# A change to a kernel

A Trainium2 kernel in Tile. Each change is traced through the code before it is run; then its result is given, and at the end why.

## The reference

~~~python
import math
import jax, jax.numpy as jnp
from jax import lax
import numpy as np
D_MODEL = 1024
BATCH = 1
SEQ = 2048
DEPTH = 1
GLA_HEADS = 4
GLA_DK = 64
GLA_DV = 128
GLA_QK_WIDTH = GLA_HEADS * GLA_DK
GLA_WIDTH = GLA_HEADS * GLA_DV
GATE_RANK = 16
GATE_NORMALIZER = 16.0
CHUNK = 64
CONV_WIDTH = D_MODEL // 2
CONV_GROUPS = 8
CONV_K = 3
MIX_WIDTH = GLA_WIDTH + CONV_WIDTH
D_FF = int(math.ceil(8 * D_MODEL / 3 / 256) * 256)
NORM_EPS = 1e-6
COL_Q = GLA_QK_WIDTH
COL_K = GLA_QK_WIDTH
COL_V = GLA_WIDTH
COL_G = GLA_WIDTH
COL_A = GATE_RANK
COL_CB = CONV_WIDTH
COL_CC = CONV_WIDTH
COL_CH = CONV_WIDTH
IN_COLS = COL_Q + COL_K + COL_V + COL_G + COL_A + COL_CB + COL_CC + COL_CH
kernel_name = "hymba_gla_shortconv_block"
def rmsnorm(x, g):
    xf = x.astype(jnp.float32)
    y = xf * lax.rsqrt(jnp.mean(xf * xf, axis=-1, keepdims=True) + NORM_EPS)
    return (y * g.astype(jnp.float32)).astype(x.dtype)
def gla_chunked(q, k, v, log_a):
    bsz, seq, heads, dk = q.shape
    dv = v.shape[-1]
    n_chunks = seq // CHUNK
    def to_chunks(t):
        return t.astype(jnp.float32).reshape(bsz, n_chunks, CHUNK, heads, t.shape[-1]).transpose(1, 0, 3, 2, 4)
    q, k, v, log_a = to_chunks(q), to_chunks(k), to_chunks(v), to_chunks(log_a)
    b = jnp.cumsum(log_a, axis=-2)
    b_last = b[..., -1:, :]
    q_i = q * jnp.exp(b)
    k_i = k * jnp.exp(-b)
    k_s = k * jnp.exp(b_last - b)
    causal = jnp.tril(jnp.ones((CHUNK, CHUNK), dtype=bool))
    scores = jnp.einsum('nbhck,nbhsk->nbhcs', q_i, k_i)
    scores = jnp.where(causal, scores, 0.0)
    o_intra = jnp.einsum('nbhcs,nbhsv->nbhcv', scores, v)
    chunk_kv = jnp.einsum('nbhsk,nbhsv->nbhkv', k_s, v)
    chunk_decay = jnp.exp(b_last[..., 0, :])
    def step(state, inp):
        dec, kv_c = inp
        return dec[..., None] * state + kv_c, state
    state0 = jnp.zeros((bsz, heads, dk, dv), jnp.float32)
    _, state_prev = lax.scan(step, state0, (chunk_decay, chunk_kv))
    o_inter = jnp.einsum('nbhck,nbhkv->nbhcv', q_i, state_prev)
    o = o_intra + o_inter
    return o.transpose(1, 0, 3, 2, 4).reshape(bsz, seq, heads, dv)
def causal_depthwise_conv(u, w):
    seq = u.shape[1]
    u_pad = jnp.pad(u, ((0, 0), (CONV_K - 1, 0), (0, 0)))
    y = w[0] * u_pad[:, 0:seq]
    for j in range(1, CONV_K):
        y = y + w[j] * u_pad[:, j:j + seq]
    return y
def setup_inputs(seed: int = 0) -> dict:
    key = jax.random.key(seed)
    ks = jax.random.split(key, 16)
    f32 = jnp.float32
    n = lambda k, shape, scale: (jax.random.normal(k, shape, f32) * scale)
    return {
        "x": n(ks[0], (BATCH, SEQ, D_MODEL), 1.0),
        "norm1_g": 1.0 + n(ks[1], (DEPTH, D_MODEL), 0.02),
        "w_in": n(ks[2], (DEPTH, D_MODEL, IN_COLS), D_MODEL ** -0.5),
        "w_gate_up": n(ks[3], (DEPTH, GATE_RANK, GLA_QK_WIDTH), GATE_RANK ** -0.5),
        "b_gate": n(ks[4], (DEPTH, GLA_QK_WIDTH), 0.01),
        "gla_norm_g": 1.0 + n(ks[5], (DEPTH, GLA_DV), 0.02),
        "conv_w": n(ks[6], (DEPTH, CONV_K, CONV_WIDTH), CONV_K ** -0.5),
        "w_out": n(ks[7], (DEPTH, MIX_WIDTH, D_MODEL), MIX_WIDTH ** -0.5),
        "norm2_g": 1.0 + n(ks[8], (DEPTH, D_MODEL), 0.02),
        "w_ffn_gate": n(ks[9], (DEPTH, D_MODEL, D_FF), D_MODEL ** -0.5),
        "w_ffn_up": n(ks[10], (DEPTH, D_MODEL, D_FF), D_MODEL ** -0.5),
        "w_ffn_down": n(ks[11], (DEPTH, D_FF, D_MODEL), D_FF ** -0.5),
        "norm_f_g": 1.0 + n(ks[12], (D_MODEL,), 0.02),
    }
def reference(x, norm1_g, w_in, w_gate_up, b_gate, gla_norm_g, conv_w, w_out,
              norm2_g, w_ffn_gate, w_ffn_up, w_ffn_down, norm_f_g):
    bsz, seq, _ = x.shape
    splits = np.cumsum([COL_Q, COL_K, COL_V, COL_G, COL_A, COL_CB, COL_CC])
    for l in range(DEPTH):
        h = rmsnorm(x, norm1_g[l])
        proj = h @ w_in[l]
        p_q, p_k, p_v, p_g, p_a, c_b, c_c, c_h = jnp.split(proj, splits, axis=-1)
        q = p_q.reshape(bsz, seq, GLA_HEADS, GLA_DK) * (GLA_DK ** -0.5)
        k = p_k.reshape(bsz, seq, GLA_HEADS, GLA_DK)
        v = p_v.reshape(bsz, seq, GLA_HEADS, GLA_DV)
        gate_logits = (p_a @ w_gate_up[l] + b_gate[l]).astype(jnp.float32)
        log_a = (jax.nn.log_sigmoid(gate_logits) / GATE_NORMALIZER).reshape(bsz, seq, GLA_HEADS, GLA_DK)
        o = gla_chunked(q, k, v, log_a)
        o = rmsnorm(o, gla_norm_g[l]).astype(x.dtype)
        o = o * jax.nn.silu(p_g.reshape(bsz, seq, GLA_HEADS, GLA_DV))
        o_gla = o.reshape(bsz, seq, GLA_WIDTH)
        u = c_c * c_h
        o_conv = c_b * causal_depthwise_conv(u, conv_w[l])
        mixed = jnp.concatenate([o_gla, o_conv], axis=-1) @ w_out[l]
        x = x + mixed
        h2 = rmsnorm(x, norm2_g[l])
        ffn = (jax.nn.silu(h2 @ w_ffn_gate[l]) * (h2 @ w_ffn_up[l])) @ w_ffn_down[l]
        x = x + ffn
    return rmsnorm(x, norm_f_g)
_drawn_inputs = setup_inputs
def setup_inputs(seed=0):
    import zlib
    import numpy as np
    out = dict(_drawn_inputs(seed))
    spreads = {}
    factors = {'b_gate': 8.0, 'gla_norm_g': 6.834, 'norm2_g': 4.98, 'norm_f_g': 2.887}
    for name, (base, spread) in spreads.items():
        noise = np.random.default_rng([zlib.crc32(name.encode()), seed]).standard_normal(out[name].shape)
        drawn = base * np.exp(spread * noise) if base else spread * noise
        out[name] = __import__('jax').numpy.asarray(drawn.astype(out[name].dtype))
    for name, factor in factors.items():
        out[name] = (out[name] * factor).astype(out[name].dtype)
    return out
~~~

## The kernel

This version passes the check below. Parts that the changes do not touch are left out, as marked.

~~~python
from contextlib import ExitStack, contextmanager
from collections import deque
from itertools import chain
import concourse.bass as bass
import concourse.tile as tile
from concourse import mybir
from concourse._compat import with_exitstack
from concourse.masks import make_identity
F32 = mybir.dt.float32
F32R = mybir.dt.float32r
U32 = mybir.dt.uint32
I32 = mybir.dt.int32
AF = mybir.ActivationFunctionType
ALU = mybir.AluOpType
PSUM = bass.MemoryType.PSUM
DRAM = bass.MemoryType.DRAM
P = 128
D = 1024
SEQ = 2048
PB = 512
NB = SEQ // PB
KD = D // P
PT = PB // P
HEADS = 4
DFF = 2816
NF = DFF // P
GROUPS = (0, 2, 5, 8)
LAST_GROUP = GROUPS[-1]
EARLY = 7
EPS = 1e-6
PRODUCTS = [
# ... lines 32 to 34 left out
LATER = ("B21", "T3", "B22", "T4")
WHOLE = ("T3", "B22", "T4")
C_G1, C_G2, C_GF, C_BG, C_GN, C_CW = 0, 8, 16, 24, 26, 27
N_SMALL = 39
@with_exitstack
def tile_hymba_block(ctx, tc, x, xt, win, wa, wgu, wout, wffn, wdown, wdown_first, small, out):
    nc = tc.nc
    act, dve, pool, pe = nc.scalar, nc.vector, nc.gpsimd, nc.tensor
    def pool_of(name, bufs, **kw):
        return ctx.enter_context(tc.tile_pool(name=name, bufs=bufs, **kw))
    const = pool_of("const", 1)
    opp = pool_of("opp", 28)
    rawp = pool_of("rawp", 2)
    wqp = pool_of("wqp", 4)
    tp = pool_of("tp", 9)
    tiny = pool_of("tiny", 2)
    ps = pool_of("ps", 8, space=PSUM)
    dram = pool_of("dram", 1, space=DRAM)
    mixing = ExitStack()
    mixer = mixing.enter_context(tc.tile_pool(name="mixer", bufs=1))
    mtiny = mixing.enter_context(tc.tile_pool(name="mtiny", bufs=2))
    bx = [mixing.enter_context(tc.tile_pool(name="bx", bufs=11)), None]
    ident = const.tile([P, P], F32, name="ident")
    make_identity(nc, ident)
    ones = const.tile([P, P], F32, name="ones")
    dve.memset(ones[:], 1.0)
    mask = mixer.tile([P, 2, P], F32, name="mask")
    dve.memset(mask[:], 1.0)
    pool.affine_select(
        out=mask[:], in_=mask[:], compare_op=ALU.is_ge, fill=0.0, base=0,
        pattern=[[0, 2], [1, P]], channel_multiplier=-1,
    )
    one_t = ones[:, 0:1]
    eps = const.tile([P, 1], F32, name="eps")
    dve.memset(eps[:], EPS)
    sml = const.tile([P, N_SMALL], F32, name="sml")
    nc.sync.dma_start(sml[:], small)
    wgu_sb = mixer.tile([96, 256], F32R, name="wgu_sb")
    wa_sb = mixer.tile([P, 23 * 32], F32R, name="wa_sb")
    dve.memset(wa_sb[:].bitcast(F32), 0.0)
    scores = mixer.tile([P, HEADS, P], F32, name="scores")
    dve.memset(scores[:], 0.0)
    carry = mixer.tile([P, HEADS, P], F32, name="carry")
    state = [mixer.tile([P, P], F32, name=f"state{i}") for i in range(2)]
    halo = mixer.tile([P, 4, 2], F32, name="halo")
    dve.memset(halo[:], 0.0)
    def scratch(name, n):
        return [
            [dram.tile([P, PB], F32, name=f"{name}{b}_{i}") for i in range(n)] for b in range(NB)
        ]
    def made_ahead(name, n):
        return dram.tile([P, PB] if n in WHOLE else [P, 2, PB], F32, name=name)
    s_kq, s_d, s_v, s_g = scratch("sk", 4), scratch("sd", 2), scratch("sv", 4), scratch("sg", 4)
    s_x1 = scratch("sx", KD)
    s_mix = [[dram.tile([P, 2, PB], F32, name=f"sm{b}_{k}") for k in range(4)] for b in range(NB)]
    s_gla = [dram.tile([P, HEADS, 2, PB], F32, name=f"sgla{b}") for b in range(NB)]
    s_act = [
        [
            {
                n: made_ahead(f"sa{half}_{m}_{n}", n)
                for n in ("B11", "B12", "B21", "B22", "T1", "T2", "T3", "T4")
            }
            for m in range(NF // 2)
        ]
        for half in range(2)
    ]
    s_h2 = {n: [dram.tile([P, PB], F32, name=f"sf{n}_{k}") for k in range(4)] for n in LATER}
# ... lines 102 to 107 left out
    def col(c):
        return sml[:, c : c + 1]
    def bank(name="mm"):
        return ps.tile([P, PB], F32, name=name, tag="mm")
    def tt(name):
        return tp.tile([P, PB], F32, name=name, tag="t")
    def bt(name, shape=(P, PB)):
        return bx[0].tile(list(shape), F32, name=name, tag="b")
    def load(dst, src):
        return nc.sync.dma_start(dst, src)
    def store(dst, src):
        return nc.sync.dma_start(dst, src)
    last_hi, last_lo, raw_loads = [], [], []
    last_out = []
    second_weights, unit_splits, unsplit = [], [], []
    @contextmanager
    def behind(marks):
        with ExitStack() as stack:
            for m in marks:
                stack.enter_context(tc.issue_after(m.ins))
            yield
    def split(src, hi, lo):
        last_hi[:] = [act.activation(hi, src, AF.Copy)]
        last_lo[:] = [dve.tensor_tensor(lo, src, hi.bitcast(F32), ALU.subtract)]
        return last_lo[0]
    def rsqrt(y, v, l, y0):
        act.activation(l, v, AF.Ln)
        e = act.activation(y0, l, AF.Exp, scale=-0.5)
        newton(y, v, l, y0)
        return e
    def newton(y, v, l, y0):
        dve.tensor_tensor(l, y0, y0, ALU.mult)
        dve.scalar_tensor_tensor(l, l, -0.5, v, ALU.mult, ALU.mult)
        dve.scalar_tensor_tensor(y, l, 1.5, y0, ALU.add, ALU.mult)
    def column_rstd(ssq, n, rb=None):
        rb = ssq if rb is None else rb
        tot = bank("tot")
        pe.matmul(tot[:], ones[:], ssq[:], start=True, stop=True)
        finish_rstd(rb, tot, n)
        return rb
    def position_rstd(n, *sums, into=()):
        s, rb = bank("rs"), bank("rb_ps")
        tot, v, l = [s[:, i * PT : (i + 1) * PT] for i in range(3)]
        y = tiny.tile([P, PT], F32, name="py", tag="py")[:]
# ... lines 152 to 163 left out
        for dst in (rb, *into):
# ... lines 165 to 167 left out
    def rsqrt_by_exponent(v, l, y):
        li = l.bitcast(I32)
        dve.tensor_scalar(li, v.bitcast(I32), 1, None, ALU.arith_shift_right)
        dve.tensor_scalar(y.bitcast(I32), li, -1, 0x5F3759DF, ALU.mult, ALU.add)
        for _ in range(3):
            dve.tensor_tensor(l, v, y, ALU.mult)
            dve.scalar_tensor_tensor(l, l, -0.5, y, ALU.mult, ALU.mult)
            dve.scalar_tensor_tensor(y, l, 1.5, y, ALU.add, ALU.mult)
    last_rep = []
    def finish_rstd(v, tot, n, rb=None):
        l, y0 = bt("l"), bt("y0")
        act.activation(l[:], tot[:], AF.Ln, bias=eps[:], scale=1.0 / n)
        act.activation(y0[:], l[:], AF.Exp, scale=-0.5)
        dve.tensor_scalar(v[:], tot[:], 1.0 / n, EPS, ALU.mult, ALU.add)
        newton((v if rb is None else rb)[:], v[:], l[:], y0[:])
    background = []
    pace, ahead, hurry = [0], [], []
    def step():
        while background:
            try:
                next(background[0])
                return
            except StopIteration:
                background.pop(0)
    def tick():
        pace[0] += 1
        if pace[0] % 2 == 0 or hurry:
            step()
        elif ahead and pace[0] % 4 == 1:
            next(ahead[0], None)
    def in_turn(one, *others):
        for other in others:
            for _ in other:
                yield
                if next(one, True) is None:
                    yield
        yield from one
    def unhurried():
        hurry.clear()
        yield
    def pause(n):
        for _ in range(n):
            yield
    def drain_background(until=lambda: False):
        while background and not until():
            step()
    def split_op(src):
        o = opp.tile([P, 2, PB], F32R, name="op", tag="op")
        split(src, o[:, 0, :], o[:, 1, :])
        return o
    def no_operands():
        return {b: [] for _, b in PRODUCTS}
    def combine(src, g, rb, put):
        order = [kj for k in range(4) for kj in ((k, 0), (k, 1), (k + 4, 1), (k + 4, 0))]
        ahead = deque()
        def fetch():
            if order:
                k, j = order.pop(0)
                h = bt("h")
                load(h[:], src(k, j))
                ahead.append((k, j, h))
        def quad():
            k, j, h = ahead.popleft()
            fetch()
            return scaled(col(g + k), rb[j], h)
# ... lines 233 to 257 left out
    def build_first(quad, w):
        ops = {b: [] for _, b in PRODUCTS}
# ... lines 260 to 262 left out
        def weight(n, i, *marks):
            with ExitStack() as stack:
                for m in (last_exp[0], *marks):
                    stack.enter_context(tc.issue_after(m.ins))
                w[n] = weight_quarter(first_raw[0][:, i, :])
        weight("A11", 0, last_copy[0])
        los.append(last_lo[0])
        for j in range(2):
            for r in range(2):
                o[r, j] = bank()
            for k in range(KD):
# ... lines 274 to 277 left out
                x = opp.tile([P, 2, PB], F32R, name="op", tag="op")
# ... lines 279 to 296 left out
        def differences(wanted):
            for n, y, a, b in (
                ("T1", (0, 0), (0, 1), (0, 0)), ("T2", (0, 0), (4, 1), (0, 0)),
                ("T3", (0, 1), (4, 1), (0, 1)), ("T4", (0, 0), (4, 0), (0, 0)),
            ):
                for k in range(4 if n in wanted else 0):
                    yy, aa, bb = [h[k + dk, j] for dk, j in (y, a, b)]
                    with tc.issue_after(los[-1].ins):
                        dve.tensor_tensor(yy[:], aa[:], bb[:], ALU.subtract)
                    o = opp.tile([P, 2, PB], F32R, name="op", tag="op")
                    ops[n].append(o)
                    if n == "T4":
                        unsplit.append((yy, o))
                    else:
                        with behind(second_weights):
                            split(yy[:], o[:, 0, :], o[:, 1, :])
        return ops, [(r, j, o[r, j], True) for j in range(2) for r in range(2)], differences
    def plain_unit(src, ops, differences):
        raw = raw_weights(src)
        us, columns = [], (("B11", "B21"), ("B12", "B22"))
        w = [weight_quarter(raw[:, i, :]) for i in (0, 1, 3, 2)]
        second_weights[:] = last_hi + last_lo
        differences(("T1", "T2", "T3"))
        for r in range(2):
            for j in range(2):
                o = bank()
                for i, n in enumerate(columns[j]):
                    for k in range(4):
                        product_step(o, w[2 * r + i], ops[n], k, i == 0)
                    tick()
                us.append((r, j, settled(o, True), False))
        return us
    halves = []
    def weight_quarter(src):
        n = src.shape[-1]
        if halves:
            h = halves.pop()
        else:
            h = wqp.tile([P, 2, PB], F32R, name="wq", tag="wq")
            if n == PB // 2:
                halves.append(h[:, :, n:])
            h = h[:, :, 0:n]
        split(src, h[:, 0, :], h[:, 1, :])
        return h
    def raw_weights(src):
        n = src.shape[-1]
        raw = rawp.tile([P, 4 * PB], F32, name="raw", tag="raw")[:, 0 : 4 * n]
        raw = raw.rearrange("p (a n) -> p a n", a=4)
        raw_loads.append(load(raw, src))
        return raw
    def unit_weights(src, raw=None):
        raw = raw_weights(src) if raw is None else raw
        n = src.shape[-1]
        a11, a12, a22, a21 = [raw[:, i, :] for i in range(4)]
        s1 = rawp.tile([P, PB], F32, name="s1", tag="s1", bufs=1)[:, 0:n]
        w = {"A11": weight_quarter(a11)}
        pool.tensor_tensor(s1, a21, a22, ALU.add)
        pool.tensor_tensor(a21, a11, a21, ALU.subtract)
        pool.tensor_tensor(a11, s1, a11, ALU.subtract)
        w["S1"] = weight_quarter(s1)
        w["S2"] = weight_quarter(a11)
        w["A12"] = weight_quarter(a12)
        w["S3"] = weight_quarter(a21)
        pool.tensor_tensor(a12, a12, a11, ALU.subtract)
        w["S4"] = weight_quarter(a12)
        w["A22"] = weight_quarter(a22)
        halves.clear()
        return w
    def product_step(o, w, op, k, first):
        n = len(op)
        c = slice(k * P, (k + 1) * P)
        wh, wl = w[:, 0, c], w[:, 1, c]
        xh, xl = op[k][:, 0, :], op[k][:, 1, :]
        pe.matmul(o[:], wh, xh, start=first and k == 0, stop=False, skip_group_check=True)
        pe.matmul(o[:], wh, xl, start=False, stop=False, skip_group_check=True)
        return pe.matmul(o[:], wl, xh, start=False, stop=k == n - 1, skip_group_check=True)
    def unit(src, ops, into=None, onto=None, raw=None):
        w = unit_weights(src, raw)
        unit_splits[:] = last_hi + last_lo
        with behind(unit_splits):
            for y, o in unsplit:
                split(y[:], o[:, 0, :], o[:, 1, :])
        unsplit.clear()
        def mul(i, o=None):
            first = o is None
            o = bank() if first else o
            n, m = PRODUCTS[i]
            for k in range(len(ops[m])):
                product_step(o, w[n], ops[m], k, first)
            tick()
            return o
        def plus(t, o):
            dve.tensor_tensor(t[:], o[:], t[:], ALU.add)
            return t
        def copied(name, o, at):
            if onto is not None:
                return plus(onto[at], o)
            t = tt(name) if into is None else into[at]
            last_out[:] = [act.activation(t[:], o[:], AF.Copy)]
            return t
        oa = mul(0)
        c11 = copied("c11", oa, (0, 0))
        ob = mul(1)
        c22 = copied("c22", ob, (1, 1))
        mul(2, oa)
        c12 = copied("c12", oa, (0, 1))
        plus(c11, mul(3))
        mul(4, oa)
        plus(c22, oa)
        mul(5, ob)
        plus(c12, ob)
        mul(6, oa)
        if into is not None or onto is not None:
            copied("c21", oa, (1, 0))
        return [(0, 0, c11, False), (1, 1, c22, False), (0, 1, c12, False), (1, 0, oa, True)]
    def settled(c, in_psum):
        if not in_psum:
            return c
        s = tt("c11")
        act.activation(s[:], c[:], AF.Copy)
        return s
    last_silu = []
    def silu(c, in_psum):
        s = tt("sg") if in_psum else c
        last_silu[:] = [act.activation(s[:], c[:], AF.Silu)]
        return s
    def row_stats(b):
        ssq = mtiny.tile([P, PT, 2], F32, name="ssq", tag="ssq")
        def fetch(t):
            xs = [bt("xn") for _ in range(2)]
            for e, xn in enumerate(xs):
                r0 = b * PB + t * P
                load(xn[:], x[r0 : r0 + P, e * PB : (e + 1) * PB])
            return xs
# ... lines 431 to 442 left out
    def rows_rstd(ssq, tables=True):
        v, l, y0 = [mtiny.tile([P, PT], F32, name=n, tag=n) for n in ("msq", "rl", "ry")]
# ... lines 445 to 462 left out
    def row_squares(t):
        act.activation(rows[t], rows[t], AF.Square, accum_out=squares[1][:, t, 0:1])
    def first_loads():
        raw = rawp.tile([P, 4, PB], F32, name="raw", tag="raw")
        first_raw[:] = [raw]
        xrs = {}
        for b in range(2):
            squares[b] = mtiny.tile([P, PT, 2], F32, name="ssq", tag="ssq")
            for t in range(PT):
                xrs[b, t] = opp.tile([P, 2 * PB], F32, name="xr", tag="op")
# ... lines 473 to 484 left out
        q2 = opp.tile([P, 2, PB], F32, name="q", tag="op")
# ... lines 486 to 502 left out
        ssq = squares[0]
# ... lines 504 to 507 left out
    def scaled(g, rb, h, into=None):
        y = h if into is None else into
        last_scaled[:] = [dve.scalar_tensor_tensor(y[:], h[:], g, rb[:], ALU.mult, ALU.mult)]
        return y
    def gate_weights():
        raw = bt("wa", (P, KD, 32))
        load(raw[:], wa)
        top = wa_sb[:, 0 : 12 * 32].rearrange("p (k e c) -> p k e c", e=6, c=16)
        low = wa_sb[:, 12 * 32 : 20 * 32].rearrange("p (k e c) -> p k e c", e=4, c=16)
        r0, r1 = raw[:, 0:4, 0:16], raw[:, 4:8, 0:16]
        with behind(second_weights):
            split(r0, top[:, :, 2, :], top[:, :, 3, :])
            split(r0, top[:, :, 4, :], top[:, :, 5, :])
            split(r1, low[:, :, 2, :], low[:, :, 3, :])
        yield
    def build_h():
        def quad(k, j):
            in_psum = j == 0 and k >= 4
            return scaled(
                col(C_G1 + k), rbs["copy" if in_psum else j], raws[j, k],
                tt("h") if in_psum else None,
            )
        return build_first(quad, first_weights)
    def h1_ahead():
        def put(n, k, h):
            if n in WHOLE:
                store(s_h1[n][k][:], h[:])
                return
            hi, lo = [bx[0].tile([P, PB], F32R, name=e, tag="b") for e in ("hi", "lo")]
            split(h[:], hi[:], lo[:])
            for e, y in enumerate((hi, lo)):
                store(s_h1[n][k][:, e, :], y[:].bitcast(F32))
# ... lines 540 to 543 left out
    def load_pairs(src):
        ops = no_operands()
        for _, n in PRODUCTS:
            ops[n] = [(load_whole if n in WHOLE else load_pair)(p) for p in src[n]]
        return ops
    def load_whole(src):
        o = opp.tile([P, 2, PB], F32R, name="op", tag="op")
        load(o[:, 1, :].bitcast(F32), src[:])
        split(o[:, 1, :].bitcast(F32), o[:, 0, :], o[:, 1, :])
        return o
    def load_pair(src):
        o = opp.tile([P, 2, PB], F32R, name="op", tag="op")
        load(o[:].bitcast(F32), src[:])
        return o
    def second_factor():
        low = slice(64, 96)
        factor = carry.rearrange("p h c -> p (h c)")
        with tc.issue_after(last_hi[0].ins):
            act.activation(wgu_sb[:], factor[0:96, 0:256], AF.Copy)
        dve.tensor_tensor(
            wgu_sb[low, :], factor[low, 0:256], wgu_sb[low, :].bitcast(F32), ALU.subtract
        )
        dve.memset(carry[:], 0.0)
    def gate(half, ops):
        a = bank("a_ps")
        names = "B11", "T1", "B21", "B22"
        for n in names:
            for k in range(4):
                q = {"B11": 3 * k + 1, "T1": 3 * k, "B21": 2 * k + 13, "B22": 2 * k + 12}[n]
                w = wa_sb[:, 32 * q : 32 * q + P]
                for e in range(2):
                    pe.matmul(
                        a[:], w, ops[n][k][:, e, :], start=(n, k, e) == ("B11", 0, 0),
                        stop=n == "B22" and k == 3 and e == 1, skip_group_check=True,
                    )
        stacks = []
        if half == 0:
            second_factor()
        for j in range(2):
            stack = bx[0].tile([96, PB], F32R, name="a_sb", tag="b")
            r, low = [slice(32 * n, 32 * n + 32) for n in (j, 1 - j)]
            act.activation(stack[r, :], a[r, :], AF.Copy)
            act.activation(stack[64:96, :], a[r, :], AF.Copy)
            dve.tensor_tensor(stack[low, :], a[r, :], stack[r, :].bitcast(F32), ALU.subtract)
            stacks.append(stack)
        yield
        for j in range(2):
            small = decays[2 * half + j] = [
                mtiny.tile([P, 2, PT], F32, name=n, tag=n, bufs=4) for n in ("em", "dn", "el")
            ]
            for i in range(2):
                z = bank("z")
                pe.matmul(
                    z[:], wgu_sb[:, i * P : (i + 1) * P], stacks[j][:], start=True, stop=True
                )
                forget_gate(2 * half + j, i, z, *small)
                yield
# ... lines 601 to 618 left out
    def in_proj(half, ops, first=None, differences=None):
        def units():
            for u in range(12):
                with ExitStack() as stack:
                    if half == 0 and u == 1:
                        stack.enter_context(tc.issue_after(last_load[0].ins))
                    if half or u > 1:
                        us = unit(win[u], ops)
                    else:
                        us = plain_unit(win[u], ops, differences) if u else first
                if half == 0 and u == 1:
                    del ops["B12"]
                    differences(("T4",))
                yield us
        units = units()
        for dst, i0 in ((s_kq, 0), (s_kq, 2), (s_v, 0), (s_v, 2)):
            for r, j, c, p in next(units):
                store(dst[2 * half + j][i0 + r][:], settled(c, p)[:])
        for i0 in (0, 2):
            for r, j, c, p in next(units):
                store(s_g[2 * half + j][i0 + r][:], silu(c, p)[:])
        background.append(gla_half(half))
        for i0 in (0, 2):
            cc = {(r, j): settled(c, p) for r, j, c, p in next(units)}
            ch = {(r, j): c for r, j, c, _ in next(units)}
            for r in range(2):
                i = i0 + r
                left = halo[:, i, :]
                for j in range(2):
                    s = tp.tile([P, PB + 2], F32, name="u", tag="t")
                    dve.tensor_tensor(s[:, 2:], ch[r, j][:], cc[r, j][:], ALU.mult)
                    act.activation(s[:, 0:2], left, AF.Copy)
                    left = s[:, PB : PB + 2]
                    y = cc[r, j]
                    act.activation(y[:], s[:, 0:PB], AF.Copy, scale=col(C_CW + i))
                    for n in (1, 2):
                        dve.scalar_tensor_tensor(
                            y[:], s[:, n : n + PB], col(C_CW + 4 * n + i), y[:], ALU.mult, ALU.add
                        )
                if half == 0:
                    act.activation(halo[:, i, :], left, AF.Copy)
            for r, j, c, _ in next(units):
                y = cc[r, j]
                dve.tensor_tensor(y[:], c[:], y[:], ALU.mult)
                hi = tp.tile([P, PB], F32R, name="hi", tag="t")
                split(y[:], hi[:], y[:].bitcast(F32R))
                dst = s_mix[2 * half + j][i0 + r]
                store(dst[:, 0, :], hi[:].bitcast(F32))
                store(dst[:, 1, :], y[:])
    def gla_half(half):
        chunks = [(b, t) for b in (2 * half, 2 * half + 1) for t in range(PT)]
        with tc.issue_after(last_silu[0].ins):
            tables = act.preload_act_table_set("natural_log_exp_and_others")
        with tc.issue_after(tables.ins):
            nxt = gla_load(*chunks[0])
        o = None
        for n, (b, t) in enumerate(chunks):
            cur = nxt
            s = gla_scores(b, t, *cur)
            yield
            if o is not None:
                gla_finish(*chunks[n - 1], *o)
                yield
            if n + 1 < len(chunks):
                nxt = gla_load(*chunks[n + 1])
            o = gla_outputs(b, t, *s)
            yield
        gla_finish(b, t, *o)
        done.add((b, t))
        yield
    decays = {}
    done = set()
    def gla_load(b, t):
        s = slice(t * P, (t + 1) * P)
        kq, e, vt, g = [bt(n, (P, 4, P)) for n in ("kq", "ee", "vt", "gt")]
        for dst, src in ((kq, s_kq[b]), (e[:, 2:4, :], s_d[b]), (vt, s_v[b]), (g, s_g[b])):
            for i, r in enumerate(src):
                load(dst[:, i, :], r[:, s])
        act.activation(e[:, 0:2, :], e[:, 2:4, :], AF.Exp, scale=-1.0 / 16.0)
        act.activation(e[:, 2:4, :], e[:, 2:4, :], AF.Exp, scale=1.0 / 16.0)
# ... lines 699 to 703 left out
    def gla_scores(b, t, kq, kt, v, g):
        sc = [ps.tile([P, 2, P], F32, name="sc", tag="mm") for _ in range(2)]
# ... lines 706 to 712 left out
        kt_ps = ps.tile([P, 2, P], F32, name="kt_ps", tag="mm")
        for i in range(2):
            pe.transpose(kt_ps[:, i, :], kq[:, i, :], ident[:])
        v_ps = ps.tile([P, HEADS, P], F32, name="v_ps", tag="mm")
# ... lines 717 to 726 left out
    def gla_outputs(b, t, kq, kt, v, g):
        first = b == 0 and t == 0
        _, dn, el = decays[b]
        o = ps.tile([P, HEADS, P], F32, name="o_ps", tag="mm")
# ... lines 731 to 734 left out
        if b < NB - 1 or t < PT - 1:
            kv = ps.tile([P, 2, P], F32, name="kv", tag="mm")
            for i in range(2):
                for e in range(2):
                    pe.matmul(
                        kv[64 * e : 64 * e + 64, i, :], kt[:, i, 64 * e : 64 * e + 64],
                        v[:, 2 * i + e, :], start=True, stop=True,
                    )
            for i in range(2):
# ... lines 744 to 746 left out
                else:
                    kvs = mtiny.tile([P, P], F32, name="kvs", tag="kvs", bufs=1)
# ... lines 749 to 752 left out
        ssq, l, y0 = [mtiny.tile([P, HEADS], F32, name=n, tag=n) for n in ("hsq", "hl", "hy")]
        sq = mtiny.tile([P, P], F32, name="sq", tag="rep")
        for h in range(HEADS):
            act.activation(sq[:], o[:, h, :], AF.Square, accum_out=ssq[:, h : h + 1])
        dve.tensor_scalar(ssq[:], ssq[:], 1.0 / P, EPS, ALU.mult, ALU.add)
        rsqrt(ssq[:], ssq[:], l[:], y0[:])
        osb = bt("osb", (P, HEADS, P))
        rs = ssq[:].rearrange("p (h c) -> p h c", c=1).to_broadcast([P, HEADS, P])
        dve.tensor_tensor(osb[:], o[:], rs, ALU.mult)
        return osb, g
    def gla_finish(b, t, osb, g):
        ot = ps.tile([P, HEADS, P], F32, name="ot", tag="mm")
        for h in range(HEADS):
            pe.transpose(ot[:, h, :], osb[:, h, :], ident[:])
        dve.scalar_tensor_tensor(osb[:], ot[:], col(C_GN), g[:], ALU.mult, ALU.mult)
        split(osb[:], g[:].bitcast(F32R), osb[:].bitcast(F32R))
        for e, y in enumerate((g, osb)):
            store(s_gla[b][:, :, e, t * P : (t + 1) * P], y[:])
    def plain_weights(src, n):
        raw = rawp.tile([P, 4, PB], F32, name="raw", tag="raw")
        load(raw[:, 0:n, :], src)
        for i in range(n):
            h = weight_quarter(raw[:, i, :])
            for k in range(4):
                yield h[:, 0, k * P : (k + 1) * P], h[:, 1, k * P : (k + 1) * P]
    def sum_squares(ssq, y, first):
        if first:
            act.activation(ssq[:], y, AF.Square)
        else:
            q = tt("q")
            act.activation(q[:], y, AF.Square)
            pool.tensor_tensor(ssq[:], ssq[:], q[:], ALU.add)
    def build_mix(half):
        def pair(b, k):
            return load_pair(s_gla[b][:, k] if k < HEADS else s_mix[b][k - HEADS])
        return [[pair(2 * half + j, k) for j in range(2)] for k in range(KD)]
    def out_proj(half, ops, ahead=None, rest=None):
        ssq = []
        ws = chain.from_iterable(plain_weights(wout[u], 4) for u in range(4))
        for d0 in range(0, KD, 2):
            o = {(e, j): bank() for e in range(2) for j in range(2)}
            for k in range(KD):
                for e in range(2):
                    wh, wl = next(ws)
                    for j in range(2):
                        m = ops[k][j]
                        pe.matmul(o[e, j][:], wh, m[:, 0, :], start=k == 0, stop=False)
                        pe.matmul(o[e, j][:], wh, m[:, 1, :], start=False, stop=False)
                    for j in range(2):
                        pe.matmul(
                            o[e, j][:], wl, ops[k][j][:, 0, :], start=False, stop=k == KD - 1
                        )
                if k == 3:
                    ys = {}
                    for e in range(2):
                        for j in range(2):
                            ys[e, j] = tt("y")
                            load(ys[e, j][:], xt[2 * half + j, :, d0 + e, :])
                if half:
                    for _ in range(1 if d0 == KD - 2 else 2):
                        next(rest if d0 == KD - 2 else ahead, None)
                tick()
            if d0 == 0:
                ssq += [
                    tiny.tile([P, PB], F32, name=f"ssx{j}", tag=f"ssx{j}", bufs=1)
                    for j in range(2)
                ]
            for e in range(2):
                for j in range(2):
                    b, dt = 2 * half + j, d0 + e
                    y = ys[e, j]
                    dve.tensor_tensor(y[:], y[:], o[e, j][:], ALU.add)
                    store(s_x1[b][dt][:], y[:])
                    sum_squares(ssq[j], y[:], dt == 0)
        return ssq
    def h2_first(ssq, ops):
        for _ in range(6):
            yield
        rb = []
        for j in range(2):
            rb.append(tiny.tile([P, PB], F32, name="rb2", tag="rb"))
            column_rstd(ssq[j], D, rb[j])
            yield
        def put(n, k, h):
            if n in LATER:
                store(s_h2[n][k][:], h[:])
            else:
                ops[n].append(split_op(h[:]))
        yield from combine(lambda k, j: s_x1[j][k][:], C_G2, rb, put)
    def h2_rest(ops):
        hs = deque()
        order = [(n, k) for n in LATER[:-1] for k in range(4)]
        def fetch():
            if order:
                n, k = order.pop(0)
                h = bt("h")
                load(h[:], s_h2[n][k][:])
                hs.append((n, h))
        for _ in range(4):
            fetch()
        while hs:
            for _ in range(2):
                n, h = hs.popleft()
                ops[n].append(split_op(h[:]))
                fetch()
            yield
        for k in range(4):
            o = opp.tile([P, 2, PB], F32R, name="op", tag="op")
            whole = o[:, 1, :].bitcast(F32)
            load(whole, s_h2[LATER[-1]][k][:])
            ops[LATER[-1]].append(o)
            unsplit.append((whole, o))
    def h2_ahead(ssq):
        rb = []
        for j in range(2):
            for _ in range(2):
                yield
            rb.append(position_rstd(D, ssq[j]))
        def put(n, k, h):
            if n in WHOLE:
                store(s_h2p[n][k][:], h[:])
            else:
                store_split(s_h2p[n][k], h)
        yield from combine(lambda k, j: s_x1[2 + j][k][:], C_G2, rb, put)
    def load_h2():
        ops, loads = no_operands(), raw_loads[-2]
        for _, n in PRODUCTS:
            for k in range(4):
                with tc.issue_after(loads.ins):
                    o = (load_whole if n in WHOLE else load_pair)(s_h2p[n][k])
                ops[n].append(o)
        return ops
    def ffn_up(half, ops):
        for m in range(NF // 2):
# ... lines 887 to 899 left out
            background.insert(0, split_later(s_act[half][m], values))
    def split_later(dst, values):
        for n, y in values:
            if n in WHOLE:
                store(dst[n][:], y[:])
        for n, y in values:
            if n not in WHOLE:
                store_split(dst[n], y)
                yield
    def store_split(dst, y):
        o = bx[1].tile([P, 2, PB], F32R, name="so", tag="so")
        split(y[:], o[:, 0, :], o[:, 1, :])
        store(dst[:], o[:].bitcast(F32))
    def act_op(half, m, n):
        return (load_whole if n in WHOLE else load_pair)(s_act[half][m][n])
    def ffn_down(half):
        y, early = {}, {}
        def group_op(m, n):
            return early.pop((m, n)) if (m, n) in early else act_op(half, m, n)
        for u, m0 in enumerate(GROUPS):
# ... lines 920 to 930 left out
            if last and half:
                begun = set()
                ssq = [
                    tiny.tile([P, PB], F32, name=f"ssx{j}", tag=f"ssx{j}", bufs=1) for j in range(2)
                ]
            for d0 in range(0, KD, 2):
# ... lines 937 to 941 left out
                if u == 0:
                    for d in (d0, d0 + 1):
                        if d < KD - 1:
                            pair = opp.tile([P, 2, PB], F32, name="y", tag="op")
# ... lines 946 to 970 left out
    def finish_later(half):
        for j in range(2):
            ssq = tiny.tile([P, PB], F32, name="ssx0", tag="ssx0", bufs=1)
# ... lines 974 to 986 left out
    def last_unit(src, ops, b12, y, ssq):
        raw = raw_weights(src)
        w = [weight_quarter(raw[:, i, :]) for i in (0, 1, 3, 2)]
        columns = (ops["B11"], ops["B21"]), (b12, ops["B22"])
        def gain(d, j):
            return act.activation(y[d, j], y[d, j], AF.Copy, scale=col(C_GF + d))
        totals = [bank("rs") for _ in range(2)]
        def add_up(j, ssq, first):
            for t in range(PT):
                pe.matmul(
                    totals[j][:, t : t + 1], ssq[:, t * P : (t + 1) * P], one_t,
                    start=first and t == 0, stop=not first, skip_group_check=True,
                )
        def factors(j):
            v, y0 = [tiny.tile([P, PT], F32, name="py", tag="py") for _ in range(2)]
            l = totals[j][:, PT : 2 * PT]
            dve.tensor_scalar(v[:], totals[j][:, 0:PT], 1.0 / D, EPS, ALU.mult, ALU.add)
            rsqrt(v[:], v[:], l, y0[:])
            rep = bt("rep", (P, PT, P))
            c = v.rearrange("p (t c) -> p t c", c=1)
            last_rep[:] = [dve.tensor_copy(rep[:], c.to_broadcast([P, PT, P]))]
            return rep
        def spread(j, rep):
            rb = bank("rb_ps")
            for t in range(PT):
                turned = pe.transpose(rb[:, t * P : (t + 1) * P], rep[:, t, :], ident[:])
            act.activation(ssq[j][:], rb[:], AF.Copy)
            return rb, turned
        def scale(j, d, rb):
            eng, by = (dve, rb) if rb is not None else (pool, ssq[j])
            eng.tensor_tensor(y[d, j], y[d, j], by[:], ALU.mult)
            store(out[2 + j, :, d, :], y[d, j])
# ... lines 1019 to 1024 left out
        for j in range(2):
            for r in range(2):
# ... lines 1027 to 1048 left out
                if not r:
                    pool.tensor_tensor(ssq[j][:], ssq[j][:], q[j][:], ALU.add)
                if j and not r:
                    add_up(0, ssq[0], True)
                    add_up(0, q[0], False)
                    rep = factors(0)
        for d in (4, 7):
            with tc.issue_after(added.ins):
                scale(0, d, rb)
        add_up(1, q[1], False)
        rep = factors(1)
        rb1, _ = spread(1, rep)
        for d in range(KD):
            scale(1, d, None if d in (2, 5) else rb1)
    act.preload_act_table_set("natural_log_exp_and_others")
    first_loads()
    for i in range(6):
        load(carry[16 * i : 16 * i + 16, 0:2, :], wgu[0:16, :].rearrange("p (h c) -> p h c", c=P))
    ops, first, differences = build_h()
    hurry.append(True)
    background.extend(
        [
# ... lines 1071 to 1075 left out
    in_proj(0, ops, first, differences)
    drain_background(lambda: len(background) < 2)
    ops = load_pairs(s_h1)
    background.append(gate(1, ops))
    in_proj(1, ops)
    drain_background(lambda: (1, PT - 1) in done)
    ssq = out_proj(0, build_mix(0))
    drain_background(lambda: (3, PT - 1) in done)
    h2 = no_operands()
    ssq = out_proj(1, build_mix(1), h2_first(ssq, h2), h2_rest(h2))
    ahead.append(h2_ahead(ssq))
    mixing.close()
    bx[:] = [
        ctx.enter_context(tc.tile_pool(name=n, bufs=bufs, reuse_waits="tile"))
        for n, bufs in (("fx", 11), ("fo", 3))
    ]
    for half in range(2):
        ffn_up(half, load_h2() if half else h2)
        ffn_down(half)
    drain_background()
    for _ in ahead[0]:
        pass
_INS = ["x", "xt", "win", "wa", "wgu", "wout", "wffn", "wdown", "wdown_first", "small"]
_OUTS = [((NB, P, KD, PB), "float32")]
def _layout(i):
# ... lines 1101 to 1106 left out
    def tiles(m, c0):
        return m[:, c0 : c0 + P].reshape(-1, P, P)
    def unit(m, c0, c1):
        t0, t1 = tiles(m, c0), tiles(m, c1)
        quads = [t0[:4], t0[4:], t1[4:], t1[:4]]
        return np.stack(quads).transpose(2, 0, 1, 3).reshape(P, 4, PB)
    win = [unit(w, s, s + P) for s in (k, q, v, v + 256, g, g + 256)]
    for i0 in (0, 256):
        win += [unit(w, s + i0, s + i0 + P) for s in (cc, ch, cb)]
# ... lines 1116 to 1123 left out
    def stream(m, n, group):
        t = np.stack([tiles(m, d * P) for d in range(KD)])
        t = t.reshape(KD // group, group, -1, P, P).transpose(0, 2, 1, 3, 4).reshape(n, 16, P, P)
        return t.transpose(0, 2, 1, 3).reshape(n, P, 4, PB)
    wd = np.asarray(i["w_ffn_down"])[0]
    def down(m0, n):
        us = []
        for d0 in range(0, KD, 2):
            t0, t1 = [tiles(wd, (d0 + e) * P)[2 * m0 : 2 * (m0 + n)] for e in range(2)]
            us.append(np.stack([t0[0::2], t0[1::2], t1[1::2], t1[0::2]]))
        return np.stack(us).transpose(0, 3, 1, 2, 4).reshape(-1, P, 4, n * P)
# ... lines 1135 to 1156 left out
def kernel(**inputs):
# ... lines 1158 to 1165 left out
    for name in _INS:
        a = given[name]
        arrays[f"in_{name}_dram"] = a
        args.append(
            nc.dram_tensor(
# ... lines 1171 to 1173 left out
    for i, (shape, dtype) in enumerate(_OUTS):
        dt = _mybir.dt.from_np(_np.dtype(dtype))
        args.append(nc.dram_tensor(f"out_{i}_dram", shape, dt, kind="ExternalOutput").ap())
# ... lines 1177 to 1182 left out
~~~

## The check

Each version is built for the chip and then run in the instruction-level simulator with its race detector on. The run must end, and the outputs must be finite and agree with the reference within bounds. A version can fail by a data race, a semaphore race, a deadlock, NaN or inf, wrong values, a read of memory that it has not written, or a refusal by the build. The simulator fills memory that was never written with NaN and refuses most reads of bytes that still belong to an earlier tile. Tile gives a tile its slot at its first write; tiles of one tag take their slots in the order in which the code first writes them, while other ready work may be reordered; a deadlock over slots is found when the kernel is built.

## Change 1, to the kernel above

~~~diff
--- before.py
+++ after.py
@@ -86,8 +86,9 @@
         return dram.tile([P, PB] if n in WHOLE else [P, 2, PB], F32, name=name)
     s_kq, s_d, s_v, s_g = scratch("sk", 4), scratch("sd", 2), scratch("sv", 4), scratch("sg", 4)
     s_x1 = scratch("sx", KD)
-    s_mix = [[dram.tile([P, 2, PB], F32, name=f"sm{b}_{k}") for k in range(4)] for b in range(NB)]
-    s_gla = [dram.tile([P, HEADS, 2, PB], F32, name=f"sgla{b}") for b in range(NB)]
+    s_mix = scratch("sm", 4)
+    s_gla = [dram.tile([P, HEADS, PB], F32, name=f"sgla{b}") for b in range(NB)]
+    s_mix4 = [dram.tile([P, PB], F32, name=f"smt{k}") for k in range(4)]
     s_act = [
         [
             {
@@ -328,7 +329,7 @@
         return us
     halves = []
     def weight_quarter(src):
-        n = src.shape[-1]
+        n = src.shape[-1] if len(src.shape) == 2 else PB
         if halves:
             h = halves.pop()
         else:
@@ -336,7 +337,10 @@
             if n == PB // 2:
                 halves.append(h[:, :, n:])
             h = h[:, :, 0:n]
-        split(src, h[:, 0, :], h[:, 1, :])
+        hi, lo = h[:, 0, :], h[:, 1, :]
+        if len(src.shape) == 3:
+            hi, lo = [y.rearrange("p (k c) -> p k c", c=P) for y in (hi, lo)]
+        split(src, hi, lo)
         return h
     def raw_weights(src):
         n = src.shape[-1]
@@ -345,10 +349,14 @@
         raw_loads.append(load(raw, src))
         return raw
     def unit_weights(src, raw=None):
-        raw = raw_weights(src) if raw is None else raw
-        n = src.shape[-1]
-        a11, a12, a22, a21 = [raw[:, i, :] for i in range(4)]
-        s1 = rawp.tile([P, PB], F32, name="s1", tag="s1", bufs=1)[:, 0:n]
+        s1 = rawp.tile([P, PB], F32, name="s1", tag="s1", bufs=1)
+        if src is None:
+            a11, a12, a22, a21 = raw
+            s1 = s1.rearrange("p (k c) -> p k c", c=P)
+        else:
+            raw = raw_weights(src) if raw is None else raw
+            a11, a12, a22, a21 = [raw[:, i, :] for i in range(4)]
+            s1 = s1[:, 0 : src.shape[-1]]
         w = {"A11": weight_quarter(a11)}
         pool.tensor_tensor(s1, a21, a22, ALU.add)
         pool.tensor_tensor(a21, a11, a21, ALU.subtract)
@@ -362,11 +370,13 @@
         w["A22"] = weight_quarter(a22)
         halves.clear()
         return w
+    def parts(o):
+        return o if isinstance(o, tuple) else (o[:, 0, :], o[:, 1, :])
     def product_step(o, w, op, k, first):
         n = len(op)
         c = slice(k * P, (k + 1) * P)
         wh, wl = w[:, 0, c], w[:, 1, c]
-        xh, xl = op[k][:, 0, :], op[k][:, 1, :]
+        xh, xl = parts(op[k])
         pe.matmul(o[:], wh, xh, start=first and k == 0, stop=False, skip_group_check=True)
         pe.matmul(o[:], wh, xl, start=False, stop=False, skip_group_check=True)
         return pe.matmul(o[:], wl, xh, start=False, stop=k == n - 1, skip_group_check=True)
@@ -660,11 +670,7 @@
             for r, j, c, _ in next(units):
                 y = cc[r, j]
                 dve.tensor_tensor(y[:], c[:], y[:], ALU.mult)
-                hi = tp.tile([P, PB], F32R, name="hi", tag="t")
-                split(y[:], hi[:], y[:].bitcast(F32R))
-                dst = s_mix[2 * half + j][i0 + r]
-                store(dst[:, 0, :], hi[:].bitcast(F32))
-                store(dst[:, 1, :], y[:])
+                store(s_mix[2 * half + j][i0 + r][:], y[:])
     def gla_half(half):
         chunks = [(b, t) for b in (2 * half, 2 * half + 1) for t in range(PT)]
         with tc.issue_after(last_silu[0].ins):
@@ -765,9 +771,7 @@
         for h in range(HEADS):
             pe.transpose(ot[:, h, :], osb[:, h, :], ident[:])
         dve.scalar_tensor_tensor(osb[:], ot[:], col(C_GN), g[:], ALU.mult, ALU.mult)
-        split(osb[:], g[:].bitcast(F32R), osb[:].bitcast(F32R))
-        for e, y in enumerate((g, osb)):
-            store(s_gla[b][:, :, e, t * P : (t + 1) * P], y[:])
+        store(s_gla[b][:, :, t * P : (t + 1) * P], osb[:])
     def plain_weights(src, n):
         raw = rawp.tile([P, 4, PB], F32, name="raw", tag="raw")
         load(raw[:, 0:n, :], src)
@@ -782,26 +786,89 @@
             q = tt("q")
             act.activation(q[:], y, AF.Square)
             pool.tensor_tensor(ssq[:], ssq[:], q[:], ALU.add)
+    def mixed(b, k):
+        return s_gla[b][:, k, :] if k < HEADS else s_mix[b][k - HEADS][:]
     def build_mix(half):
-        def pair(b, k):
-            return load_pair(s_gla[b][:, k] if k < HEADS else s_mix[b][k - HEADS])
-        return [[pair(2 * half + j, k) for j in range(2)] for k in range(KD)]
-    def out_proj(half, ops, ahead=None, rest=None):
+        return [[load_whole(mixed(2 * half + j, k)) for j in range(2)] for k in range(KD)]
+    def build_mix_sevens():
+        def slot():
+            return opp.tile([P, 2, PB], F32R, name="op", tag="op")
+        def whole(o):
+            return o[:, 1, :].bitcast(F32)
+        plain, sevens, b, t = [], no_operands(), {}, {}
+        for k in range(KD):
+            row = []
+            for j in range(2):
+                n = "B" + str(1 + k // 4) + str(1 + j)
+                o = b[n, k % 4] = slot()
+                load(whole(o), mixed(j, k))
+                lo = o[:, 1, :]
+                if n != "B21":
+                    x = t[n, k % 4] = slot()
+                    lo = x[:, 0, :]
+                split(whole(o), o[:, 0, :], lo)
+                row.append((o[:, 0, :], lo))
+                if n != "B12":
+                    sevens[n].append(row[-1])
+            plain.append(row)
+        def divide(y, n, m, k):
+            x = b[m, k][:, 1, :], t[m, k][:, 1, :]
+            split(y[:], *x)
+            sevens[n].append(x)
+        def making():
+            for k in range(4):
+                b11, b12, b22 = [whole(b[n, k]) for n in ("B11", "B12", "B22")]
+                y, z, b21 = [tt(n) for n in ("ty", "tz", "b21")]
+                load(b21[:], mixed(0, k + 4))
+                pool.tensor_tensor(y[:], b12, b11, ALU.subtract)
+                pool.tensor_tensor(z[:], b22, b12, ALU.subtract)
+                yield
+                divide(y, "T1", "B11", k)
+                divide(z, "T3", "B12", k)
+                yield
+                pool.tensor_tensor(y[:], b22, y[:], ALU.subtract)
+                yield
+                divide(y, "T2", "B22", k)
+                pool.tensor_tensor(y[:], y[:], b21[:], ALU.subtract)
+                store(s_mix4[k][:], y[:])
+                yield
+        def fourth():
+            for k in range(4):
+                lo, hi = t["B12", k][:, 0, :], b["B12", k][:, 0, :]
+                load(lo.bitcast(F32), s_mix4[k][:])
+                split(lo.bitcast(F32), hi, lo)
+                sevens["T4"].append((hi, lo))
+        return plain, sevens, making(), fourth
+    def out_proj(half, ops, ahead=None, rest=None, sevens=None, fourth=None):
         ssq = []
-        ws = chain.from_iterable(plain_weights(wout[u], 4) for u in range(4))
+        ws = chain.from_iterable(plain_weights(wout[u], 4) for u in range(2 if sevens else 4))
         for d0 in range(0, KD, 2):
+            if sevens and d0 >= KD // 2:
+                onto = {}
+                for r, j in ((0, 0), (1, 1), (0, 1), (1, 0)):
+                    onto[r, j] = tt("y")
+                    load(onto[r, j][:], xt[2 * half + j, :, d0 + r, :])
+                raw = raw_weights(wout[d0 // 2]).rearrange("p a (b e c) -> p (a b) e c", e=2, c=P)
+                quads = [raw[:, 4 * h : 4 * h + 4, e, :] for e, h in ((0, 0), (0, 1), (1, 1), (1, 0))]
+                unit(None, sevens, onto=onto, raw=quads)
+                tick()
+                for r, j in ((0, 0), (1, 1), (0, 1), (1, 0)):
+                    y = onto[r, j]
+                    store(s_x1[2 * half + j][d0 + r][:], y[:])
+                    sum_squares(ssq[j], y[:], False)
+                continue
             o = {(e, j): bank() for e in range(2) for j in range(2)}
             for k in range(KD):
                 for e in range(2):
                     wh, wl = next(ws)
                     for j in range(2):
                         m = ops[k][j]
-                        pe.matmul(o[e, j][:], wh, m[:, 0, :], start=k == 0, stop=False)
-                        pe.matmul(o[e, j][:], wh, m[:, 1, :], start=False, stop=False)
+                        xh, xl = parts(m)
+                        pe.matmul(o[e, j][:], wh, xh, start=k == 0, stop=False)
+                        pe.matmul(o[e, j][:], wh, xl, start=False, stop=False)
                     for j in range(2):
-                        pe.matmul(
-                            o[e, j][:], wl, ops[k][j][:, 0, :], start=False, stop=k == KD - 1
-                        )
+                        xh, _ = parts(ops[k][j])
+                        pe.matmul(o[e, j][:], wl, xh, start=False, stop=k == KD - 1)
                 if k == 3:
                     ys = {}
                     for e in range(2):
@@ -811,6 +878,10 @@
                 if half:
                     for _ in range(1 if d0 == KD - 2 else 2):
                         next(rest if d0 == KD - 2 else ahead, None)
+                if sevens:
+                    next(ahead, None)
+                    if d0 == 2 and k == 4:
+                        fourth()
                 tick()
             if d0 == 0:
                 ssq += [
@@ -1079,7 +1150,8 @@
     background.append(gate(1, ops))
     in_proj(1, ops)
     drain_background(lambda: (1, PT - 1) in done)
-    ssq = out_proj(0, build_mix(0))
+    plain, sevens, making, fourth = build_mix_sevens()
+    ssq = out_proj(0, plain, making, sevens=sevens, fourth=fourth)
     drain_background(lambda: (3, PT - 1) in done)
     h2 = no_operands()
     ssq = out_proj(1, build_mix(1), h2_first(ssq, h2), h2_rest(h2))
~~~

### Trace

1. Hunks in order.
- DRAM scratch: `s_mix` becomes [P, PB], `s_gla` [P, HEADS, PB], new `s_mix4`.
- `weight_quarter`, `unit_weights`: accept 3-D quads; the `s1` tile() call moves up.
- `parts` and `product_step`: operands may be (hi, lo) tuples.
- `in_proj`, `gla_finish`: split dropped, whole values stored; tag "t" loses `hi`.
- `mixed`, `build_mix` with `load_whole`, new `build_mix_sevens` (tags "op", "t", `s_mix4`).
- `out_proj`: for half 0, d0 = 0, 2 plain, d0 = 4, 6 through `unit`; `making` stepped each k, `fourth()` at d0 = 2, k = 4.

2. Slots of tag "op" (`bufs` 28). `build_mix_sevens` takes 16 `b` tiles and 12 `t` tiles (none for B21): 28. Can they all be live? `load_pairs(s_h1)` tiles are last read in `in_proj(1)` and `gate(1)`, and the `unsplit` list is cleared in `unit`, so the pool empties before these are written. `fourth` and `divide` allocate nothing. `build_mix(1)` tiles wait until the last unit reads sevens; that unit needs only "raw", "wq", "s1", "t" and "mm" slots. The GLA background uses "b", "mm" and mtiny. No cycle runs through "op".

3. Indices. k = 0, j = 0: n = B11, key (B11, 0), source `s_gla[0][:, 0, :]`. k = 5, j = 1: n = B22, key (B22, 1), source `s_mix[1][1]`. k = 7, j = 0: B21, key 3, `s_mix[0][3]`. In `making`, `mixed(0, k + 4)` is B21 tile k again, reloaded because its whole slot was overwritten by its own lo. All sources for blocks 0, 1 are stored before: `drain_background(lambda: (1, PT - 1) in done)`.

4. Hazards inside the split tiles. For B11, B12, B22: whole in `b[:,1]`, hi in `b[:,0]`, lo in `t[:,0]`. `divide` overwrites `b[m][:,1]` (whole) and first writes `t[m][:,1]`. Are the wholes read before being overwritten? Trip k: y = b12 − b11, z = b22 − b12; then T1 into B11's, T3 into B12's; then y = b22 − y; then T2 into B22's. b11 and b12 are read in step 1, b22 in step 3, before its divide in step 4. Tile tracks these WAR pairs. Of these tiles, plain matmuls read only `b[:,0]` and `t[:,0]`.

5. Pace of `making`: 4 yields × 4 k = 16 steps; d0 = 0 and d0 = 2 give 8 + 8 `next(ahead, None)` calls. Mapping: d0 = 0 covers making k = 0, 1; d0 = 2, loop k = 0..3 covers making k = 2; loop k = 4..7 covers making k = 3. The 16th call runs `store(s_mix4[3][:], y[:])` at d0 = 2, k = 7.

6. `fourth()` runs at `d0 == 2 and k == 4`, right after `next(ahead, None)` call number 8 + 5 = 13. Has every `s_mix4[k]` been stored? Call 4 stores s_mix4[0], call 8 s_mix4[1], call 12 s_mix4[2]. Call 13 executes only the first segment of making k = 3: the b21 load and two subtractions. The store of `s_mix4[3]` is traced at call 16. `fourth` loops `for k in range(4)` and issues `load(lo.bitcast(F32), s_mix4[k][:])` for k = 3 at call 13, three steps before the write.

7. Recount of step 5, since the generator could run ahead elsewhere. `making` is not put in `background` or in the global `ahead` list; `tick()` uses the outer `ahead`, which is empty until `ahead.append(h2_ahead(ssq))`. The branch `if half:` is skipped for half 0. The first `next` runs from the start to the first yield, so call n ends at yield n. Yields per trip: after the two subtractions, after the two divides, after `b22 − y`, after the store: four. Call 13 ends at the first yield of trip k = 3. The count holds: the load of `s_mix4[3]` precedes its only writer in program order. Tile orders the later store after the read (WAR), so the read sees DRAM nobody wrote. This is certain on every schedule.

8. What the read does. `s_mix4[3]` is a DRAM-pool tile with its own name, never written before. Here the first access is a read. The DMA pulls unwritten bytes into `t[B12, 3][:, 0, :]`; the simulator either refuses the read as unwritten memory or delivers NaN, which `split` passes to T4 and the last product `mul(6, oa)`, then into `c21`, `s_x1`, and the output. The first event is the read itself.

9. The targets of `fourth`: hi and lo of B12 tiles, plain k = 0..3, j = 1. At d0 = 2, k = 4 the plain matmuls for k = 0..3 are already traced, and `sevens` excludes B12 by `if n != "B12"`. Overwriting is safe there; T3 lives in the other halves `[:,1]`.

10. Algebra of the unit. T1 = B12 − B11, T2 = B22 − T1, T3 = B22 − B12, T4 = T2 − B21. `differences` in `build_first` forms T1 = h[0,1] − h[0,0], T2 = h[4,1] − T1, T3 = h[4,1] − h[0,1], T4 = T2 − h[4,0]: the same. Quads: `stream` orders tiles by (k, e) within wout[u]; a covers 4 tiles, (a b) is k, e the column tile. Quads (e0, k 0–3), (e0, k 4–7), (e1, k 4–7), (e1, k 0–3) match a11, a12, a22, a21 of `_layout.unit`. `onto` keys (r, j) are added through `plus`, (1, 0) via `copied("c21", ...)`. `ws` has 2 × 16 pairs for two d0 rounds of 16. `PRODUCTS` itself is left out.

11. Tag "t" (9 slots). At d0 = 0, k = 3: making trip 0 holds y, z, b21, all finished by call 4; `ys` takes 4; trip 1 takes 3; `sum_squares` q takes 1. Peak about 8. The unit branch: 4 `onto` plus q. No wait depends on a later instruction, so these slots free in turn.

12. Legality. GpSimd operands are SBUF only: wholes of op tiles, "t" tiles, 3-D raw views with dim 0 the partition. The DMA loads use an F32 bitcast of F32R tiles, so no cast. `load_whole(mixed(...))` takes `src[:]` of an AP with 2 KiB contiguous rows. SBUF pools are unchanged in size.

13. Weighing. The slot counts, the algebra and the overwrite order close. One fault is certain: `fourth()` loads `s_mix4[3]` at call 13, while its store comes at call 16. The expected first failure is a read of never-written DRAM; NaN in T4 would be the consequence if the read is let through, and a builder refusal over a read before first write is a smaller possibility.

Verdict before the run: it reads memory that it has not written, or goes out of bounds (chance of passing: 4 in 100).

### Result

The version produced NaN or inf.

~~~text
NonfiniteError: smt3_222 has 65536 nan elements, 100%
~~~

## Trying a fix

Step 6 found it: `smt3` is `s_mix4[3]`, and its 65536 NaN elements are all 128 × 512, loaded at call 13 before the store at call 16. A repair must trace `fourth()` after call 16, hence at k = 7; the other three tiles need no change.

~~~diff
--- before.py
+++ after.py
@@ -881,5 +881,5 @@
                 if sevens:
                     next(ahead, None)
-                    if d0 == 2 and k == 4:
+                    if d0 == 2 and k == KD - 1:
                         fourth()
                 tick()
~~~

At d0 = 2, k = 7 the sixteenth `next(ahead, None)` has traced the last store, so all four loads follow their writers. The B12 halves are then past every plain matmul, and the seven products first read T4 in the unit at d0 = 4. No tile or slot is added. What remains is whatever the NaN hid: a value error through the left-out `PRODUCTS`, or a bound missed by rounding. Both look unlikely. Chance of passing: 87 in 100.

The patched version gave wrong values.

~~~text
output 0 (1, 2048, 1024): relative error 5.511e-01 (under 2e-2 is asked for); farthest at (0, 43, 646): 16.115877151489258 for -0.5182811617851257
~~~

### A second try, on top of the first

The first fault is gone: the output is finite, and a sign that the NaN hid now shows. Relative error 5.511e-01 stands against 2e-2; the farthest place, position 43 and column 646, lies in block 0, column tile 5, where the unit at d0 = 4 puts (1, 0). In `unit`, `oa` holds A11·B11 + S2·T2 + S3·T3 before `mul(6, oa)` adds, likely, A22·T4. C21 then needs T4 = B21 − T2. `differences` forms it as h[4, 0] − h[0, 0], with h[0, 0] already T2. `making` instead stores `y` minus `b21`, the opposite sign, and step 10 wrongly calls the two the same. A repair must swap the operands there; `unit` is shared with callers whose T4 is right. T1, T2 and T3 agree.

~~~diff
--- before.py
+++ after.py
@@ -830,5 +830,5 @@
                 yield
                 divide(y, "T2", "B22", k)
-                pool.tensor_tensor(y[:], y[:], b21[:], ALU.subtract)
+                pool.tensor_tensor(y[:], b21[:], y[:], ALU.subtract)
                 store(s_mix4[k][:], y[:])
                 yield
~~~

With T4 = B21 − T2 the last product cancels the unwanted terms of C21, so column tiles 5 and 7 of blocks 0 and 1 come out right. Writing over the second operand repeats the form of the T2 line. No slot, wait or transfer changes. The remaining risk is another wrong value that the large error covered, but the weight quads and the other three outputs recount correctly. Chance of passing: 95 in 100.

The patched version passed the check.

The run of the first try confirms the order fix: the output became finite. The second, made with both patches, confirms the sign; neither version was run on a chip. The two patches together cure both faults. Against "must trace `fourth()` after call 16", only the load for k = 3 must; tiles 0 to 2 lose their earlier loads, and splitting the loop by k would keep them. Against "column tiles 5 and 7 of blocks 0 and 1", the key (1, 0) is block 0 alone. The product list behind `mul(6, oa)` is left out, so the pairing of A22 with T4 there was a guess; the sign of T4 itself follows from the printed `differences`, and the pass bears it out.

## Why change 1 failed

Dependencies follow traced order: a load traced before its store cannot wait for it. The rule is in how Tile records reads and writes. Before the change `out_proj` for half 0 formed no T4, and its operands were loaded after `in_proj` and `drain_background` had traced their stores.

The second rule comes from `differences` and `unit`: the last product is only ever added, and `unit_weights` splits `a22` without negating it, so here the minus sign has to sit in T4.

A chip would be harmed by the order fault too: the code would split stale DRAM bytes into the fourth T4 operand.

The trace in hindsight. The forecast was right about the failure and the cause that the message reports, but it named a read of unwritten memory as the kind of failure, while the run reported NaN in the unwritten tile. Steps 6 and 7 decided it. Step 8's doubt is settled: the unwritten tile is reported through its NaN fill, and the build did not refuse.

Step 10 is false in "T4 = T2 − B21" being "the same" as `differences`, whose entry `("T4", (0, 0), (4, 0), (0, 0))` gives B21 − T2. Step 13's claim that the algebra closes is therefore false too: a sign fault was missed, which the first try's run exposed and the patched version removes.

Step 8's `mul(6, oa)` for T4 rested on the left-out `PRODUCTS`, step 10's quad order on the left-out `stream` call, and step 2's GLA tags on partly left-out functions.

To carry over. When a generator is stepped by `next` from another loop and its results pass through scratch DRAM, number the calls and check that each load is traced after the segment that stores that tile. When operands are rebuilt for an existing product scheme, compare each subtraction's operand order with the existing builder.
